# A change to a kernel

A Trainium2 kernel in raw Bass for eight cores. Each change is traced through the code before it is run; then its result is given, and at the end why.

## The inputs

From the reference program:

~~~python
D_MODEL = 1024
BATCH = 8
SEQ = 2048
DEPTH = 1
D_MIX = D_MODEL
N_DN_HEADS = 4
DN_HEAD_DIM = 128
D_DN = N_DN_HEADS * DN_HEAD_DIM
D_SC = D_MIX - D_DN
DN_CONV = 4
SC_CONV = 3
CHUNK = 64
D_FF = 4 * D_MODEL
EPS = 1e-6
D_IN = 4 * D_DN + 2 * N_DN_HEADS + 3 * D_SC
SPLIT_OFFSETS = (3 * D_DN, 4 * D_DN, 4 * D_DN + N_DN_HEADS, 4 * D_DN + 2 * N_DN_HEADS,
                 4 * D_DN + 2 * N_DN_HEADS + D_SC, 4 * D_DN + 2 * N_DN_HEADS + 2 * D_SC)
def setup_inputs(seed: int = 0) -> dict:
    key = jax.random.key(seed)
    ks = jax.random.split(key, 20)
    L, D = DEPTH, D_MODEL
    def nrm(k, shape, scale):
        return jax.random.normal(k, shape, jnp.float32) * scale
    def gain(k, shape):
        return 1.0 + 0.02 * jax.random.normal(k, shape, jnp.float32)
    dt = jnp.exp(jax.random.uniform(ks[9], (L, N_DN_HEADS), jnp.float32,
                                    float(np.log(1e-3)), float(np.log(1e-1))))
    return {
        "x": jax.random.normal(ks[0], (BATCH, SEQ, D), jnp.float32),
        "c": jax.random.normal(ks[1], (BATCH, D), jnp.float32),
        "w_ada": nrm(ks[2], (L, D, 6 * D), 0.5 * D ** -0.5),
        "b_ada": nrm(ks[3], (L, 6 * D), 0.01),
        "pre_mix_norm_w": gain(ks[4], (L, D)),
        "post_mix_norm_w": gain(ks[5], (L, D)),
        "w_in": nrm(ks[6], (L, D, D_IN), D ** -0.5),
        "dn_conv_w": nrm(ks[7], (L, DN_CONV, 3 * D_DN), DN_CONV ** -0.5),
        "dn_a_log": jnp.log(jax.random.uniform(ks[8], (L, N_DN_HEADS), jnp.float32, 1.0, 16.0)),
        "dn_dt_bias": dt + jnp.log(-jnp.expm1(-dt)),
        "dn_norm_w": gain(ks[10], (L, DN_HEAD_DIM)),
        "sc_conv_w": nrm(ks[11], (L, SC_CONV, D_SC), SC_CONV ** -0.5),
        "w_out": nrm(ks[12], (L, D_MIX, D), D_MIX ** -0.5),
        "pre_ffn_norm_w": gain(ks[13], (L, D)),
        "post_ffn_norm_w": gain(ks[14], (L, D)),
        "w_ff1": nrm(ks[15], (L, D, D_FF), D ** -0.5),
        "w_ff2": nrm(ks[16], (L, D_FF, D), D_FF ** -0.5),
    }
~~~

## The kernel

This version passes the check below. Parts that the changes do not touch are left out, as marked.

~~~python
import contextlib
import numpy as np
import ml_dtypes
import concourse.bass as bass
import concourse.mybir as mybir
from concourse.bass_utils import run_bass_kernel_spmd
F32 = mybir.dt.float32
BF16 = mybir.dt.bfloat16
ALU = mybir.AluOpType
AF = mybir.ActivationFunctionType
NCORES = 8
SEQ = 2048
D = 1024
DIN = 3592
NH = 4
DH = 128
DFF = 4096
EPS = 1e-6
NT = SEQ // 128
GT = 4
NGR = NT // GT
GTOK = GT * 128
NEG = -1e9
WIN_C0 = [0, 512, 1024, 1536, 2056, 2568, 3080]
WIN_Q, WIN_Z, WIN_B, WIN_C, WIN_H = 0, 3, 4, 5, 6
GATE_C0 = 2048
TB = 2
NG = NT // TB
NHS = 8
NBLK = NG * 4
NPRE = 4
NACC = 3
DN_STEPS = 25
def v4(ap):
    return ap.rearrange("p (h n) -> p h n", h=4)
def bc_inner(col4):
    return col4.unsqueeze(2).to_broadcast([128, 4, 128])
def bc_mid(m):
    return m.unsqueeze(1).to_broadcast([128, 4, 128])
class Ticks:
    def __init__(self):
        self.parts = [{}, {}, {}]
        self.now = 0
        self.small = set()
    def room(self, lag):
        while any(self.now + lag + d in self.small for d in (-1, 0, 1)):
            lag += 1
        self.small.add(self.now + lag)
        return lag
    def put(self, part, lag, step):
        self.parts[part].setdefault(self.now + lag, []).append(step)
    def listed(self):
        end = max(max(p) for p in self.parts if p) + 1
        return [s for n in range(end) for p in self.parts for s in p.get(n, [])]
def spread(items, a, b):
    return [(a + (b - a) * (i + 0.5) / len(items), it) for i, it in enumerate(items)]
def order_a():
    tk = Ticks()
    def half(kind, idx, part, second):
        tk.put(0, 0, (kind, idx, part, second))
        if not second:
            return
        if kind == "q":
            g, c = idx // 12, idx % 12
            tk.put(1, 0, ("q", idx, 0, 2))
            for j in range(3):
                tk.put(1, 1 + j, ("q", idx, 0, 3 + j))
            tk.put(1, 4, ("q", idx, 0, 6))
            tk.put(1, 5, ("q", idx, 0, 7))
            if c < 8 and c % 2 == 1:
                tk.put(1, 6, ("ssq", g * 4 + c // 2, 0, 0))
                tk.put(1, tk.room(7), ("ssq", g * 4 + c // 2, 0, 1))
            if c == 7:
                for k in range(3):
                    tk.put(1, 10 + k, ("gb", g, 0, k))
                lag = tk.room(13)
                for k in range(3):
                    tk.put(1, lag + k, ("gb", g, 0, 3 + k))
        elif kind == "z":
            tk.put(1, 0, ("z", idx, 0, 2))
            tk.put(1, 0, ("z", idx, 0, 3))
        elif kind == "sc":
            tk.put(1, 0, ("sc", idx, part, 2))
            if part == 1:
                for j in range(3):
                    tk.put(1, 1 + j, ("sc", idx, 1, 3 + j))
        elif kind == "op":
            tk.put(1, 0, ("op", idx, part, 2))
            tk.put(1, 1, ("op", idx, part, 3))
    def ln_group(g, at, gap):
        for p in range(2):
            t0 = g * GT + 2 * p
            base = at + p * 4 * gap
            for a in range(2):
                for k in range(3):
                    tk.put(1, base + a * gap + k, ("ln", t0 + a, 0, k))
            tk.put(1, base + 2 * gap + 2, ("ht", t0 // 2, 0, 0))
            tk.put(0, base + 2 * gap + 3, ("ht", t0 // 2, 0, 1))
    def place(t, k):
        if t == NT - 3:
            return t * DN_STEPS / 2.0 + k * 0.72
        if t == NT - 1:
            return t * DN_STEPS / 2.0 - 6.5 + k * 0.8
        return t * DN_STEPS / 2.0 + k
    delta = sorted([(place(t, k), t, k) for t in range(NT) for k in range(DN_STEPS)])
    ln_group(0, 0, 3)
    tk.now += 22
    at, ready, cur, since = 0, [], None, 0
    for r in range(NGR + 1):
        more = r < NGR
        tk.now += 1
        units = []
        if more:
            tk.put(0, 0, ("gates", r, 0, 0))
            tk.small.add(tk.now)
            units += spread([("q", r * 12 + c, 0) for c in range(12)], 0, 0.85)
        if r > 0:
            ss = []
            for i in range(4 * r - 4, 4 * r):
                ss += [("sc", i, 0), ("sc", i, 1), ("z", i, 0), ("sc", i, 2)]
            units += spread(ss, 0, 0.9)
        units = [it for _, it in sorted(units)]
        if r + 1 < NGR:
            ln_group(r + 1, 2, 6 if r > 0 else 3)
        ada = [("ada", j, 0, 0) for j in range(4, 12)] if r == 1 else []
        side = [[("lnb", t, 0, k)] for t in range(TB) for k in range(7)] if not more else []
        if side:
            side.append([("lnb", t, 0, 7) for t in range(TB)] + [("h2", 0, 0, 0)])
        n_dn = 0 if r == 0 else len([d for d in delta if d[0] < r * 50 or not more])
        n_tick = 2 * (len(units) + (8 if r > 1 else 2))
        start, t0 = at, tk.now
        while units or cur or at < n_dn or ada or side or (ready and not more):
            n = tk.now - t0
            if cur:
                half(*cur, 1)
                cur = None
            else:
                late = any(u[0] == "sc" for u in units)
                due = [x for x in ready if x[0] <= tk.now and not (x[1][1] // GT == r - 1 and (late or r == 1))]
                if due and (not units or since >= 3) and not any(tk.now + d in tk.small for d in range(3)):
                    cur, since = due[0][1], 0
                    ready.remove(due[0])
                elif units:
                    cur, since = units.pop(0), since + 1
                if cur:
                    half(*cur, 0)
            if ada and n % 7 == 4:
                tk.put(1, tk.room(0), ada.pop(0))
            if side and n >= 6 and not (units and side[0][0][1] > 0):
                for step in side.pop(0):
                    tk.put(1, 0, step)
            want = 2 * (n + 1) if not more else (n + 1) * (n_dn - start) // n_tick
            left = 2
            while at < n_dn and at - start < want and left > 0:
                _, t, k = delta[at]
                tk.put(2, 0, ("dn", t, 0, k))
                at += 1
                left -= 1
                if k == DN_STEPS - 1:
                    ready += [(tk.now + 3, ("op", t, nh)) for nh in range(2)]
            tk.now += 1
        if r == 0:
            tk.now += 8
    return tk.listed()
def order_b():
    out = []
    side_ln = [[("lnb", t, 0, k) for t in range(g * TB, g * TB + TB) for k in range(8)] + [("h2", g, 0, 0)] for g in range(NG)]
    out += [("ff1", 0, p, 0) for p in range(NHS // 2)]
    for b in range(NBLK):
        g = b // 4
        if b + 1 < NBLK:
            out += [("ff1", b + 1, p, 0) for p in range(NHS // 2)]
        for u in range(4):
            out.append(("ff2", b, u, 0))
            if b % 4 == 3 and u % 2 == 1:
                out += [("epi", g, u // 2, k) for k in range(5)]
            elif b % 4 < 3 and g + 1 < NG and not (b % 4 == 0 and u < 2):
                out += side_ln[g + 1][:2]
                side_ln[g + 1] = side_ln[g + 1][2:]
    assert not any(side_ln[1:])
    return out
OA = order_a()
OB = order_b()
RING = {}
for _s in OA:
    if (_s[0] in ("q", "z", "sc", "op") and _s[3] == 0) or _s[0] in ("gates", "ada") or (_s[0] == "ssq" and _s[3] == 1) or (_s[0] == "gb" and _s[3] == 3):
        RING[_s[:3]] = 4 + len(RING)
RING_USER = {n: key for key, n in RING.items()}
RING_DONE = {}
for _s in OA:
    if _s[:3] in RING and not (_s[0] in ("q", "z", "sc", "op") and _s[3] != 1) and not (_s[0] == "ssq" and _s[3] != 1) and not (_s[0] == "gb" and _s[3] != 3):
        RING_DONE[_s[:3]] = 5 + len(RING_DONE)
assert len(RING_DONE) == len(RING)
PRE_USE = {}
for _s in OA:
    if (_s[0] in ("q", "z") and _s[3] == 2) or (_s[0] == "sc" and _s[2:] == (0, 2)):
        PRE_USE[_s[:2]] = len(PRE_USE)
PRE_USER = {n: key for key, n in PRE_USE.items()}
ACC_USE = {}
for _s in OA:
    if (_s[0] == "q" and _s[3] == 2) or (_s[0] == "sc" and _s[2:] == (1, 3)):
        ACC_USE[_s[:2]] = len(ACC_USE)
ACC_USER = {n: key for key, n in ACC_USE.items()}
T0_USE = [(_s[0], _s[1]) for _s in OA if (_s[0] == "ht" and _s[3] == 0) or (_s[0] == "dn" and _s[3] == 24) or (_s[0] == "lnb" and _s[3] == 7 and _s[1] % 2 == 0)]
T1_USE = [(_s[0], _s[1]) for _s in OA if (_s[0] == "ht" and _s[3] == 0) or (_s[0] == "dn" and _s[3] == 2) or (_s[0] == "lnb" and _s[3] == 7 and _s[1] % 2 == 0)]
SM_AT = {}
for _s in OA:
    if _s[0] == "gates" or (_s[0] == "ssq" and _s[3] == 1) or (_s[0] == "gb" and _s[3] == 3):
        SM_AT[_s[:2]] = len(SM_AT) + 1
PE_MARKS = ["gr", "tr", "mk", "kk", "qk", "x0"]
for _k in range(1, 7):
    PE_MARKS += ["y%d" % _k] + (["x%d" % _k] if _k < 6 else []) + ["w%d" % _k]
PE_MARKS += ["s1", "pr", "o", "s3", "tro"]
ACT_MARKS = ["egr", "DT", "X0"]
for _k in range(1, 7):
    ACT_MARKS += (["X%d" % _k] if _k < 6 else []) + ["W%d" % _k]
ACT_MARKS += ["vn", "sq", "Sb", "oc"]
DVE_MARKS = ["vk", "qke", "BT", "att", "W0"] + ["Y%d" % _k for _k in range(1, 7)] + ["r", "S", "ov", "on", "onz"]
POOL_MARKS = ["grep", "dg", "pw"]
PE_AT = {m: i + 1 for i, m in enumerate(PE_MARKS)}
ACT_AT = {m: i + 1 for i, m in enumerate(ACT_MARKS)}
DVE_AT = {m: i + 1 for i, m in enumerate(DVE_MARKS)}
POOL_AT = {m: i + 1 for i, m in enumerate(POOL_MARKS)}
PD_FILLS = ["gr", "kk", "qk", "x0"]
for _k in range(1, 7):
    PD_FILLS += ["y%d" % _k] + (["x%d" % _k] if _k < 6 else []) + ["w%d" % _k]
PD_FILLS += ["s1", "pr", "o", "s3"]
PD_FREED = {"gr": ("act", "DT"), "kk": ("dve", "BT"), "qk": ("dve", "att"), "x0": ("act", "X0"),
            "s1": ("dve", "r"), "pr": ("act", "vn"), "o": ("dve", "on"), "s3": ("dve", "S")}
for _k in range(1, 7):
    PD_FREED.update({"y%d" % _k: ("dve", "Y%d" % _k), "x%d" % _k: ("act", "X%d" % _k), "w%d" % _k: ("act", "W%d" % _k)})
PD_NO = {m: i for i, m in enumerate(PD_FILLS)}
FF_AT = [("sc", NT - GT, 0, 2), ("z", NT - GT, 0, 2), [s for s in OA if s[0] == "sc" and s[2:] == (2, 2)][-1], ("dn", NT - 1, 0, 8)]
def build_program():
    nc = bass.Bass("TRN2", target_bir_lowering=False)
    def din(name, shape, dt=F32):
        return nc.dram_tensor(name, list(shape), dt, kind="ExternalInput").ap()
    x_d = din("x", [SEQ, D])
    ccol_d = din("ccol", [128, 8])
    wada_d = din("w_ada", [D, 6 * D]).rearrange("(kc p) n -> p kc n", p=128)
    badac_d = din("b_ada_col", [128, 6, 8])
    bada_d = din("b_ada", [6 * D])
    wprec_d = din("w_pre_col", [128, 8])
    wpreffnc_d = din("w_preffn_col", [128, 8])
    wpost_d = din("w_post", [D])
    wpostffn_d = din("w_postffn", [D])
    win_d = din("w_in", [D, DIN]).rearrange("(kc p) n -> p kc n", p=128)
    cw_d = din("dn_conv_col", [128, 12, 4])
    alog_d = din("dn_a_log", [NH])
    dtb_d = din("dn_dt_bias", [NH])
    nw_d = din("dn_norm_w", [DH]).rearrange("(p o) -> p o", o=1)
    scw_d = din("sc_conv_col", [128, 4, 3])
    wout_d = din("w_out", [D, D]).rearrange("(kc p) n -> p kc n", p=128)
    wff1_d = din("w_ff1", [D, DFF]).rearrange("(kc p) n -> p kc n", p=128)
    wff2_d = din("w_ff2", [DFF, D]).rearrange("(fc p) n -> p fc n", p=128)
    identb_d = din("ident_bf", [128, 128], BF16)
    tri_d = din("tri", [128, 128])
    masks_d = din("masks", [128, 8, 128], BF16)
    out_d = nc.dram_tensor("out", [SEQ, D], F32, kind="ExternalOutput").ap()
    st = contextlib.ExitStack()
    with st:
        TOTAL = 212736
        arena_t = st.enter_context(nc.sbuf_tensor("arena", [128, TOTAL // 2], BF16))
        class Arena:
            def __init__(self, base, size):
                self.base, self.size, self.cur = base, size, 0
            def alloc(self, nbytes, dt=BF16):
                nbytes = (nbytes + 15) // 16 * 16
                assert self.cur + nbytes <= self.size, (self.cur, nbytes, self.size)
                off = self.base + self.cur
                self.cur += nbytes
                ap = arena_t[:, off // 2:(off + nbytes) // 2]
                return ap.bitcast(F32) if dt == F32 else ap
        P_SZ, R1_SZ, R3_SZ, A_SZ = 16 * 1024, 64 * 1024, 34 * 1024, 64 * 1024
        BS_SZ = TOTAL - (P_SZ + R1_SZ + R3_SZ + A_SZ)
        R1_BASE, R3_BASE, A_BASE, BS_BASE = P_SZ, P_SZ + R1_SZ, P_SZ + R1_SZ + R3_SZ, P_SZ + R1_SZ + R3_SZ + A_SZ
        AP_ = Arena(0, P_SZ)
        R1 = arena_t[:, R1_BASE // 2:R3_BASE // 2]
        R3 = arena_t[:, R3_BASE // 2:A_BASE // 2]
        RA = arena_t[:, A_BASE // 2:BS_BASE // 2]
        WIN_BYTES = 8 * DIN * 2
        A1t = Arena(R1_BASE + WIN_BYTES, R1_SZ - WIN_BYTES)
        AA = Arena(A_BASE, A_SZ)
# ... lines 284 to 286 left out
        pbanks = [st.enter_context(nc.psum_tensor("pb%d" % i, [128, 512], F32)) for i in range(6)]
        pbanks = [t[:, :] for t in pbanks]
        ptbs = [st.enter_context(nc.psum_tensor("ptb%d" % i, [128, 1024], BF16)) for i in range(2)]
        ptbs = [t[:, :] for t in ptbs]
        PD = [pbanks[2:4], pbanks[4:6]]
# ... lines 292 to 326 left out
        hT3 = AA.alloc(8 * GTOK * 2).rearrange("p (k n) -> p k n", k=8)
        hTs = [ocatT[:, :, (g + 1) * GTOK:(g + 2) * GTOK] for g in range(NGR - 1)] + [hT3]
        wst2 = [hT3, wout_r[:, 4096:8192].rearrange("p (k n) -> p k n", k=8)]
        xin2 = wout_r[:, 2048:4096].bitcast(F32)
        PREB = (GTOK + 3) * 4
        PRE = [AA.alloc(PREB, F32) for _ in range(2)]
        ACC = [AA.alloc(GTOK * 4, F32) for _ in range(2)]
        late_r = AA.alloc(12 * GTOK * 2)
        qkvT.append(late_r.rearrange("p (c n) -> p c n", c=12))
        Sst = AA.alloc(2048, F32)
        XN = [ABt.alloc(2048) for _ in range(2)]
        xin = ABt.alloc(4096, F32)
        PRE.append(ABt.alloc(PREB, F32))
        PRE.append(A1t.alloc(PREB, F32))
        ACC.append(A1t.alloc(GTOK * 4, F32))
        SQ_r = A1t.alloc(2 * GTOK * 2)
        SQ = SQ_r.rearrange("p (c n) -> p c n", c=2)
        gx, ax, ss = A1t.alloc(128, F32), A1t.alloc(128, F32), A1t.alloc(128, F32)
        Lk, GG = A1t.alloc(64, F32), A1t.alloc(128, F32)
        class Group:
            def __init__(self):
                self.gl, self.vks = ABs.alloc(128, F32), ABs.alloc(128, F32)
                self.bd, self.egl, self.qeps = ABs.alloc(64, F32), ABs.alloc(64, F32), ABs.alloc(64, F32)
        GRP = [Group(), Group()]
        halo = ABs.alloc(12 * 3 * 4, F32).rearrange("p (c j) -> p c j", c=12)
        halo2 = ABs.alloc(4 * 2 * 4, F32).rearrange("p (c j) -> p c j", c=4)
        SCOL = [ABs.alloc(16, F32) for _ in range(4)]
        class Set:
            def __init__(self, ar, ay):
# ... lines 356 to 367 left out
                self.oc = ABs.alloc(48, F32)
        set_base = A_BASE + AA.cur
        DNS = [Set(AA, AA), Set(AA, A1t)]
        XE = [late_r[:, i * 2048:(i + 1) * 2048].bitcast(F32) for i in range(3)]
        XE += [Arena(set_base + i * 4096, 4096).alloc(4096, F32) for i in range(5)]
        assert set_base + 5 * 4096 <= A_BASE + AA.cur
        def x_of(t):
            return XE[t] if t < 8 else xin2 if t in (9, 11) else xin
# ... lines 376 to 378 left out
        XB = [None, None, AB2.alloc(4096, F32), AB2.alloc(4096, F32)]
        hidT = [AB2.alloc(NHS * TB * 128 * 2).rearrange("p (k n) -> p k n", k=NHS) for _ in range(2)]
        XB[0], XB[1] = AB2.alloc(4096, F32), AB2.alloc(4096, F32)
        RT = [AB2.alloc(2048, F32) for _ in range(2)]
        BCL = [ABs.alloc(16, F32) for _ in range(2)]
        BCE = [ABs.alloc(16, F32) for _ in range(2)]
        XN2 = [SQ_r, ACC[2].bitcast(BF16), early.bitcast(BF16)]
        ETM = [crep_r.bitcast(F32), masks_r.bitcast(F32)]
        def xn2_of(t):
            return XN2[min(t, 2)]
        def sem(name):
            return st.enter_context(nc.semaphore(name))
# ... lines 391 to 427 left out
        sc_tap = sem("sc_tap")
# ... lines 429 to 451 left out
        ADA_POS = {0: 1, 1: 0, 3: 3, 4: 2}
        ADA_INC = {0: 1, 1: 2, 2: 2, 3: 1, 4: 2, 5: 2}
        ada_after = np.cumsum([ADA_INC[j // 2] for j in range(12)]).tolist()
        BST_USE = {j: i for i, j in enumerate([4, 5, 10, 11])}
        GBP, GBA = 11, 6
        def ring_done(kind, idx, part):
            return RING_DONE[(kind, idx, part)]
        def ring_bank(kind, idx, part):
            return pbanks[RING[(kind, idx, part)] % 2]
        def pre_of(kind, idx):
            return PRE[PRE_USE[(kind, idx)] % NPRE]
        def acc_of(kind, idx):
            return ACC[ACC_USE[(kind, idx)] % NACC]
        def mark(sems, table, size, t, m):
            return sems[t % 2], t // 2 * size + table[m]
        def pe_mark(t, m):
            return mark(d_pe, PE_AT, len(PE_MARKS), t, m)
        def act_mark(t, m):
            return mark(d_act, ACT_AT, len(ACT_MARKS), t, m)
        def dve_mark(t, m):
            return mark(d_dve, DVE_AT, len(DVE_MARKS), t, m)
        def pool_mark(t, m):
            return mark(d_pool, POOL_AT, len(POOL_MARKS), t, m)
        def set_bank(t, m):
            return PD[t % 2][(t // 2 * len(PD_FILLS) + PD_NO[m]) % 2]
        def x_landed(eng, t):
            if t < 8:
                eng.wait_ge(xe_in[t // 2], 32)
            elif t in (9, 11):
                eng.wait_ge(xin_in[1], 16 * (t // 2 - 3))
            else:
                eng.wait_ge(xin_in[0], 16 * (t // 2 - 3 if t < 12 else t - 9))
        def heads():
            return [slice(h * 128, (h + 1) * 128) for h in range(NH)]
# ... lines 486 to 498 left out
        def acc_free(eng, kind, idx):
            n = ACC_USE[(kind, idx)]
            if n < NACC:
                return
            was, j = ACC_USER[n - NACC]
            if was == "q":
                eng.wait_ge(qk_dve, j + 1)
            else:
                eng.wait_ge(sc_dve, j + 1)
        def old_group(eng, g, m):
            if g >= 2:
                for t in (4 * (g - 2) + 2, 4 * (g - 2) + 3):
                    eng.wait_ge(*dve_mark(t, m))
        def pe_program(pe):
            def fill(kind, idx, part):
                n = RING[(kind, idx, part)]
                if n - 2 < 4:
                    pe.wait_ge(ada_dve, ada_after[n - 2])
                    return pbanks[n % 2]
                was, j, at = RING_USER[n - 2]
                if was == "q":
                    pe.wait_ge(tap_act, j + 1)
                elif was == "z":
                    pe.wait_ge(zg_dve, j + 1)
                elif was == "sc":
                    pe.wait_ge((sc_act, sc_ch, sc_dve)[at], j + 1)
                elif was == "op":
                    pe.wait_ge(yo_dve, 2 * j + at + 1)
                elif was == "ada":
                    pe.wait_ge(ada_dve, ada_after[j])
                else:
                    pe.wait_ge(sm_act, SM_AT[(was, j)])
                return pbanks[n % 2]
            def ada(j, ps):
                stg = wst[j] if j < 4 else wst2[j % 2]
                if j < 4:
# ... lines 535 to 546 left out
            def t_free(uses, n, act_side):
                if n == 0:
                    return
                was, j = uses[n - 1]
                if was == "ht":
                    pe.wait_ge(hT_act if act_side else hT_dve, 4 * (j + 1))
                elif was == "dn":
                    pe.wait_ge(*(act_mark(j, "oc") if act_side else dve_mark(j, "vk")))
                else:
                    pe.wait_ge(h2_act if act_side else h2_dve, 4)
            def lnb(t):
                pe.wait_ge(lb_act, 2 * t + 2)
                if t >= 2:
                    pe.wait_ge(h2_act, 4 * (t // 2))
                    pe.wait_ge(h2_dve, 4 * (t // 2))
                elif t == 0:
                    t_free(T0_USE, T0_USE.index(("lnb", 0)), True)
                    t_free(T1_USE, T1_USE.index(("lnb", 0)), False)
                for kc in range(8):
                    at = (kc % 4) * 256 + t % 2 * 128
                    i = pe.transpose(ptbs[kc // 4][:, at:at + 128], xn2_of(t)[:, kc * 128:(kc + 1) * 128], ident)
                i.then_inc(lb_pe, 1)
            pe.wait_ge(cact_dve, 13)
            for j in range(4):
                if j >= 2:
                    pe.wait_ge(ada_dve, ada_after[j - 2])
                ada(j, pbanks[j % 2])
            for kind, idx, part, step in OA:
                if kind == "ht" and step == 0:
                    if idx == 0:
                        pe.wait_ge(const_in[0], 16)
                    pe.wait_ge(ln_act, 4 * idx + 4)
                    t_free(T0_USE, T0_USE.index(("ht", idx)), True)
                    t_free(T1_USE, T1_USE.index(("ht", idx)), False)
                    for a in range(2):
                        for kc in range(8):
                            at = (kc % 4) * 256 + a * 128
                            i = pe.transpose(ptbs[kc // 4][:, at:at + 128], XN[a][:, kc * 128:(kc + 1) * 128], ident)
                    i.then_inc(ht_pe, 1)
                elif kind == "gates":
# ... lines 587 to 590 left out
                    ps = fill(kind, idx, part)
                    for t in range(GT):
                        for kc in range(8):
                            i = pe.matmul(ps[:, t * 8:t * 8 + 8], lhsT=hTs[idx][:, kc, t * 128:(t + 1) * 128], rhs=wgate_s[:, kc, :], start=(kc == 0), stop=(kc == 7))
                    i.then_inc(ring_pe, 1)
                elif kind in ("q", "z", "sc") and step < 2:
                    if kind == "q":
                        g, c, sl = idx // 12, idx % 4, idx % 12 // 4
                    elif kind == "z":
                        g, c, sl = idx // GT, idx % GT, WIN_Z
                    else:
                        g, c, sl = idx // 4, idx % 4, (WIN_C, WIN_H, WIN_B)[part]
# ... lines 603 to 613 left out
                elif kind == "op" and step < 2:
                    if step == 0:
                        if idx == 0:
                            pe.wait_ge(wout_rdy, 2)
                        pe.wait_ge(*act_mark(idx, "oc"))
                        pe.wait_ge(sc_dve, 4 * (idx // GT + 1))
                        fill(kind, idx, part)
                    ps = ring_bank(kind, idx, part)
# ... lines 622 to 625 left out
                elif kind == "ssq" and step == 1:
                    pe.wait_ge(sq_dve, idx + 1)
                    ps = fill(kind, idx, part)
                    for j in range(2):
                        for t in range(GT):
                            i = pe.matmul(ps[:, j * 4 + t:j * 4 + t + 1], lhsT=SQ[:, j, t * 128:(t + 1) * 128], rhs=onesb[:, 0:1])
                    i.then_inc(ring_pe, 1)
                elif kind == "gb" and step == 3:
# ... lines 634 to 637 left out
                    pe.matmul(ps[:, 16:32], lhsT=onesf, rhs=g4).then_inc(ring_pe, 1)
                elif kind == "ada":
                    ada(idx, fill(kind, idx, part))
                elif kind == "lnb" and step == 7:
                    lnb(idx)
                elif kind == "dn":
                    t, g = idx, idx // GT
                    B, inc = DNS[t % 2], d_pe[t % 2]
                    qkv = qkvT[g % 2]
                    cols = slice(t % GT * 128, (t % GT + 1) * 128)
                    def bank(m):
                        n = t // 2 * len(PD_FILLS) + PD_NO[m]
                        if n >= 2:
                            r0, was = divmod(n - 2, len(PD_FILLS))
                            eng, at = PD_FREED[PD_FILLS[was]]
                            pe.wait_ge(*(act_mark if eng == "act" else dve_mark)(2 * r0 + t % 2, at))
                        elif t < 2:
                            pe.wait_ge(ada_dve, ada_after[3])
                        return set_bank(t, m)
# ... lines 657 to 746 left out
            for kind, i0, i1, i2 in OB:
                if kind == "lnb" and i2 == 7:
                    lnb(i0)
                elif kind == "ff1":
# ... lines 751 to 758 left out
                    if n < 2:
                        pe.wait_ge(yo_dve, 2 * NT)
                    else:
                        pe.wait_ge(relu_act, n - 1)
# ... lines 763 to 788 left out
        def act_program(act):
# ... lines 790 to 793 left out
            def lnb(t, k):
                xb, xn2 = XB[t % 4], xn2_of(t)
                bc = BCL[t % 2]
                if k == 4:
                    act.wait_ge(lb_dve, 5 * t + 5)
                    act.activation(out=xn2, in_=xb, func=AF.Square, accum_out=bc[:, 2:3]).then_inc(lb_act, 1)
                elif k == 6:
                    act.wait_ge(lb_pool, 4 * t + 4)
                    act.activation(out=xn2, in_=xb, func=AF.Identity, scale=bc[:, 3:4]).then_inc(lb_act, 1)
            def h2(g):
                act.wait_ge(lb_pe, TB * (g + 1))
                for kc in range(4):
                    act.activation(out=yT[:, kc, g * 256:(g + 1) * 256], in_=ptbs[0][:, kc * 256:(kc + 1) * 256], func=AF.Identity,
                                   bias=modc[:, 3, kc:kc + 1], scale=modc[:, 2, kc:kc + 1]).then_inc(h2_act, 1)
            for kind, idx, part, step in OA:
# ... lines 809 to 847 left out
                elif kind == "ssq" and step == 1:
                    b = idx % 4
                    act.wait_ge(ring_pe, ring_done(kind, idx, part))
                    if idx >= 4:
                        act.wait_ge(gb_pool, GBP * (idx // 4 - 1) + 9)
                    act.copy(out=ss[:, b * 8:b * 8 + 8], in_=ring_bank(kind, idx, part)[:, 0:8]).then_inc(sm_act, 1)
                elif kind == "gb":
                    G = GRP[idx % 2]
                    if step == 1:
# ... lines 857 to 860 left out
                        act.wait_ge(sm_act, SM_AT[("ssq", 4 * idx + 3)])
                        act.activation(out=Lk.rearrange("p (t h) -> p t h", t=4), in_=ss[:, 16:32].rearrange("p (h t) -> p t h", t=4), func=AF.Ln, bias=EPS).then_inc(gb_act, 1)
                        act.wait_ge(gb_act, GBA * idx + 3)
                        old_group(act, idx, "ov")
# ... lines 865 to 898 left out
                elif kind == "dn":
                    t, g = idx, idx // GT
                    B, G, inc = DNS[t % 2], GRP[g % 2], d_act[t % 2]
                    if step == 1:
                        act.wait_ge(*pe_mark(t, "gr"))
                        act.activation(out=B.egr, in_=set_bank(t, "gr"), func=AF.Exp).then_inc(inc, 1)
                    elif step == 3:
                        act.wait_ge(*pe_mark(t, "mk"))
                        act.wait_ge(gb_pool, GBP * g + 10)
                        for h, hs in enumerate(heads()):
                            c = t % GT * 4 + h
                            i = act.activation(out=B.DT[:, hs], in_=set_bank(t, "gr")[:, hs], func=AF.Exp, bias=G.bd[:, c:c + 1])
                        i.then_inc(inc, 1)
# ... lines 912 to 955 left out
        def dve_program(dve):
# ... lines 957 to 972 left out
            dve.tensor_scalar(out=cwt, in0=cwt, scalar1=0.5, scalar2=None, op0=ALU.mult).then_inc(cact_dve, 1)
            def ada(j, ps):
                vec, half = j // 2, j % 2
                had = ada_after[j] - ADA_INC[vec]
                dve.wait_ge(ring_pe, j + 1 if j < 4 else ring_done("ada", j, 0))
                if vec in (2, 5):
                    Gs = (Gm if vec == 2 else Gf)[:, half * 512:(half + 1) * 512]
# ... lines 980 to 996 left out
            def lnb(t, k):
# ... lines 998 to 1004 left out
                elif k in (2, 3):
                    nh = k - 2
                    hs = slice(nh * 512, (nh + 1) * 512)
                    if nh == 0:
                        dve.wait_ge(lb_pool, 4 * t + 2)
                        if t == 1:
                            dve.wait_ge(sc_dve, 4 * NGR)
                        elif t >= 3:
                            dve.wait_ge(lb_pe, t)
# ... lines 1014 to 1020 left out
            def h2(g):
                dve.wait_ge(lb_pe, TB * (g + 1))
                for kc in range(4, 8):
                    dve.tensor_scalar(out=yT[:, kc, g * 256:(g + 1) * 256], in0=ptbs[1][:, (kc - 4) * 256:(kc - 3) * 256],
                                      scalar1=modc[:, 2, kc:kc + 1], scalar2=modc[:, 3, kc:kc + 1], op0=ALU.mult, op1=ALU.add).then_inc(h2_dve, 1)
            for j in range(4):
                ada(j, pbanks[j % 2])
            for kind, idx, part, step in OA:
                if kind == "ht" and step == 1:
                    g = idx // 2
# ... lines 1031 to 1077 left out
                            dve.tensor_tensor(out=pre[:, 3:3 + GTOK], in0=ring_bank("sc", idx, 1), in1=pre[:, 3:3 + GTOK], op=ALU.mult).then_inc(sc_ch, 1)
# ... lines 1079 to 1090 left out
                        dve.tensor_tensor(out=ocatT[:, 4 + c, g * GTOK:(g + 1) * GTOK], in0=ring_bank("sc", idx, 2), in1=acc_of("sc", idx), op=ALU.mult).then_inc(sc_dve, 1)
                elif kind == "op":
# ... lines 1093 to 1097 left out
                    elif step == 3:
                        u = 2 * idx + part
                        dve.wait_ge(yo_act, u + 1)
                        dve.tensor_copy(out=yT[:, part * 4:(part + 1) * 4, idx * 128:(idx + 1) * 128], in_=v4(ring_bank("op", idx, part))).then_inc(yo_dve, 1)
                elif kind == "ada":
                    ada(idx, ring_bank("ada", idx, 0))
                elif kind == "lnb":
                    lnb(idx, step)
                elif kind == "h2":
                    h2(idx)
                elif kind == "dn":
                    t, g = idx, idx // GT
                    B, G, inc = DNS[t % 2], GRP[g % 2], d_dve[t % 2]
                    qkv = qkvT[g % 2]
                    cols = slice(t % GT * 128, (t % GT + 1) * 128)
                    if step == 2:
                        dve.wait_ge(*pe_mark(t, "tr"))
                        dve.wait_ge(gb_act, GBA * (g + 1))
                        dve.tensor_tensor(out=B.vk.rearrange("p (c n) -> p c n", c=8), in0=ptbs[1].rearrange("p (c n) -> p c n", c=8),
                                          in1=G.vks[:, t % GT * 8:t % GT * 8 + 8].unsqueeze(2).to_broadcast([128, 8, 128]), op=ALU.mult).then_inc(inc, 1)
                    elif step == 3:
                        dve.wait_ge(*act_mark(t, "egr"))
# ... lines 1120 to 1143 left out
                    elif step == 21:
# ... lines 1145 to 1150 left out
                        for h, hs in enumerate(heads()):
                            c = t % GT * 4 + h
                            i = dve.scalar_tensor_tensor(out=Sst[:, hs], in0=Sst[:, hs], scalar=G.egl[:, c:c + 1], in1=set_bank(t, "s3")[:, hs], op0=ALU.mult, op1=ALU.add)
                        i.then_inc(inc, 1)
                    elif step == 22:
                        dve.wait_ge(*act_mark(t, "sq"))
                        dve.wait_ge(gb_pool, GBP * (g + 1))
                        dve.scalar_tensor_tensor(out=B.oc[:, 4:8], in0=B.oc[:, 0:4], scalar=1.0 / DH, in1=G.qeps[:, t % GT * 4:t % GT * 4 + 4], op0=ALU.mult, op1=ALU.add).then_inc(inc, 1)
                    elif step == 23:
                        dve.wait_ge(*pool_mark(t, "pw"))
# ... lines 1161 to 1193 left out
        def pool_program(pool):
# ... lines 1195 to 1216 left out
            def root(out, in_, scale, shift, done, before):
                pool.tensor_scalar(out=out, in0=in_, scalar1=scale, scalar2=shift, op0=ALU.mult, op1=ALU.add).then_inc(done, 1)
                pool.wait_ge(done, before + 1)
                pool.tensor_tensor(out=out, in0=out, in1=nhalf[:, 0:1], op=ALU.pow).then_inc(done, 1)
            def lnb(t, k):
                bc = BCL[t % 2]
                if k == 1:
                    pool.wait_ge(lb_dve, 5 * t + 1)
                    root(bc[:, 1:2], bc[:, 0:1], 1.0 / D, EPS, lb_pool, 4 * t)
                elif k == 5:
                    pool.wait_ge(lb_act, 2 * t + 1)
                    root(bc[:, 3:4], bc[:, 2:3], 1.0 / D, EPS, lb_pool, 4 * t + 2)
            def load_ff1(i):
                pool.dma_start(out=ff1_s[i], in_=wff1_d[:, :, i * 512:(i + 1) * 512]).then_inc(ff1_in[i], 16)
            def load_ff2(i):
                pool.dma_start(out=ff2_s[:, i * 4:(i + 1) * 4, :], in_=wff2_d[:, i * 4:(i + 1) * 4, :]).then_inc(ff2_in[i], 16)
            for kind, idx, part, step in OA:
# ... lines 1234 to 1252 left out
                    pool.tensor_copy(out=pre_of("sc", idx)[:, 1:3], in_=halo2[:, c, :]).then_inc(pre2_head, 1)
# ... lines 1254 to 1256 left out
                    pool.tensor_copy(out=halo2[:, idx % 4, :], in_=pre_of("sc", idx)[:, GTOK + 1:GTOK + 3]).then_inc(halo2_saved, 1)
                elif kind == "gb":
                    G = GRP[idx % 2]
# ... lines 1260 to 1262 left out
                    if step == 0:
# ... lines 1264 to 1269 left out
                        pool.wait_ge(gb_pool, g0 + 2)
                        pool.tensor_scalar(out=ax, in0=gx, scalar1=-1.0, scalar2=0.0, op0=ALU.mult, op1=ALU.max).then_inc(gb_pool, 1)
                        pool.wait_ge(gb_pool, g0 + 3)
                        pool.tensor_scalar(out=gx, in0=gx, scalar1=0.0, scalar2=None, op0=ALU.max).then_inc(gb_pool, 1)
                        pool.wait_ge(gb_pool, g0 + 4)
                        pool.tensor_tensor(out=ax, in0=ax, in1=gx, op=ALU.add).then_inc(gb_pool, 1)
                    elif step == 2:
# ... lines 1277 to 1282 left out
                        pool.wait_ge(sm_act, SM_AT[("ssq", 4 * idx + 3)])
                        pool.tensor_scalar(out=G.qeps.rearrange("p (t h) -> p t h", t=4), in0=ss[:, 0:16].rearrange("p (h t) -> p t h", t=4),
                                           scalar1=EPS * DH, scalar2=EPS * EPS * DH, op0=ALU.mult, op1=ALU.add).then_inc(gb_pool, 1)
                        pool.wait_ge(gb_act, GBA * idx + 4)
                        pool.wait_ge(gb_pool, g0 + 7)
                        pool.tensor_tensor(out=G.bd.rearrange("p (t h) -> p t h", t=4), in0=s8[:, :, 4:8], in1=Lk.rearrange("p (t h) -> p t h", t=4), op=ALU.subtract).then_inc(gb_pool, 1)
                    elif step == 4:
# ... lines 1290 to 1292 left out
                        pool.wait_ge(gb_pool, g0 + 10)
                        pool.tensor_tensor(out=Lk, in0=G.bd, in1=GG[:, 16:32], op=ALU.add).then_inc(gb_pool, 1)
                elif kind == "ada":
                    if idx < 10:
                        pool.wait_ge(ring_pe, ring_done("ada", idx, 0))
                        pool.dma_start(out=wst2[idx % 2], in_=wada_d[:, :, (idx + 2) * 512:(idx + 3) * 512]).then_inc(wst2_in[idx % 2], 16)
                    elif idx == 11:
                        pool.wait_ge(ada_dve, ada_after[11])
                        pool.wait_ge(ln_act, 2 * 12)
                        for i in range(2):
                            pool.dma_start(out=wout_s[:, :, i * 512:(i + 1) * 512], in_=wout_d[:, :, i * 512:(i + 1) * 512]).then_inc(wout_in[i], 16)
                elif kind == "lnb":
                    lnb(idx, step)
                elif kind == "dn":
                    t, g = idx, idx // GT
                    B, G, inc = DNS[t % 2], GRP[g % 2], d_pool[t % 2]
                    if step == 0:
                        pool.wait_ge(gb_pool, GBP * g + 7)
                        if t >= 2:
                            pool.wait_ge(*pe_mark(t - 2, "s3"))
                        else:
                            pool.wait_ge(ln_act, 2 * 8)
                        pool.tensor_copy(out=v4(B.grep), in_=bc_inner(G.gl[:, t % GT * 8:t % GT * 8 + 4])).then_inc(inc, 1)
                    elif step == 4:
                        pool.wait_ge(*dve_mark(t, "BT"))
                        pool.affine_select(out=v4(B.BT), in_=v4(B.BT), pattern=[[0, 4], [1, 128]], compare_op=ALU.not_equal, fill=-1.0, base=0, channel_multiplier=-1).then_inc(inc, 1)
                    elif step == 22:
                        pool.wait_ge(*dve_mark(t, "ov"))
                        pool.tensor_tensor(out=B.oc[:, 8:12], in0=B.oc[:, 4:8], in1=nhalf, op=ALU.pow).then_inc(inc, 1)
                if (kind, idx, part, step) == FF_AT[0]:
                    pool.wait_ge(ring_pe, ring_done("q", 12 * NGR - 1, 0))
                    for i in range(3):
                        load_ff1(i)
                elif (kind, idx, part, step) == FF_AT[1]:
                    for t in range(NT - 8, NT - 4):
                        pool.wait_ge(*pe_mark(t, "qk"))
                        pool.wait_ge(*dve_mark(t, "qke"))
                    load_ff2(0)
                elif (kind, idx, part, step) == FF_AT[2]:
                    pool.wait_ge(sc_dve, 4 * NGR)
                    pool.wait_ge(zg_dve, NT)
                    pool.wait_ge(halo2_saved, 4 * NGR)
                    load_ff1(3)
                    load_ff2(1)
                    load_ff1(4)
                    load_ff1(5)
                    load_ff2(2)
                    load_ff1(6)
                elif (kind, idx, part, step) == FF_AT[3]:
                    for t in range(NT - 4, NT):
                        pool.wait_ge(*pe_mark(t, "qk"))
                        pool.wait_ge(*dve_mark(t, "qke"))
                    load_ff2(3)
            for t in (NT - 2, NT - 1):
                pool.wait_ge(*dve_mark(t, "onz"))
                pool.wait_ge(*act_mark(t, "oc"))
            pool.wait_ge(lb_pe, TB)
            load_ff1(7)
            for i in range(4, 8):
                load_ff2(i)
            for kind, i0, i1, i2 in OB:
                if kind == "lnb":
                    lnb(i0, i2)
                elif kind == "epi" and i2 == 2:
                    t = i0 * TB + i1
                    bc = BCE[t % 2]
                    pool.wait_ge(ep_dve, 5 * t + 1)
                    root(bc[:, 3:4], bc[:, 2:3], 1.0 / D, EPS, ep_pool, 2 * t)
        def sp_program(sp):
            loads = [(ident, identb_d), (tri, tri_d), (masks, masks_d), (nwc, nw_d), (dtb, dtb_d.partition_broadcast(128)),
                     (alog, alog_d.partition_broadcast(128)), (ccol, ccol_d), (cwt, cw_d), (scwt, scw_d), (badac, badac_d), (wnc[:, 0, :], wprec_d), (wnc[:, 1, :], wpreffnc_d)]
            def load_x(t, signal):
                sp.dma_start(out=x_of(t), in_=x_d[t * 128:(t + 1) * 128, :]).then_inc(signal, 16)
            for i in (6, 5, 9, 10, 11, 0):
                sp.dma_start(out=loads[i][0], in_=loads[i][1]).then_inc(const_in[i], 16)
            for t in range(4):
                load_x(t, xe_in[t // 2])
            for i in (7, 4, 1, 3, 8, 2):
                sp.dma_start(out=loads[i][0], in_=loads[i][1]).then_inc(const_in[i], 16)
            for t in range(4, 8):
                load_x(t, xe_in[t // 2])
            load_x(8, xin_in[0])
            load_x(9, xin_in[1])
            def load_b(j):
                vec, half = j // 2, j % 2
                cols = slice(half * 512, (half + 1) * 512)
                sp.dma_start(out=(Gm if vec == 2 else Gf)[:, cols], in_=bada_d[j * 512:(j + 1) * 512].partition_broadcast(128)).then_inc(bst_in[0], 16)
                sp.dma_start(out=bst, in_=(wpost_d if vec == 2 else wpostffn_d)[cols].partition_broadcast(128)).then_inc(bst_in[1], 16)
            for kind, idx, part, step in OA:
                if kind == "ln" and step == 0:
                    if idx == 3:
                        load_b(4)
                    if idx >= 10:
                        sp.wait_ge(ln_act, 2 * (idx if idx >= 13 else idx - 1))
                        load_x(idx, xin_in[1 if idx == 11 else 0])
                elif kind == "ada" and idx in (4, 5, 10):
                    sp.wait_ge(ada_dve, ada_after[idx])
                    load_b({4: 5, 5: 10, 10: 11}[idx])
            sp.wait_ge(ln_act, 2 * NT)
            sp.wait_ge(ht_pe, NT // 2)
            for t in range(4):
                if t == 2:
                    sp.wait_ge(ring_pe, ring_done("op", NT - 1, 1))
                sp.dma_start(out=XB[t], in_=x_d[t * 128:(t + 1) * 128, :]).then_inc(xb_in[t], 16)
            for t in range(NT):
                sp.wait_ge(ep_dve, 5 * (t + 1))
                sp.dma_start(out=out_d[t * 128:(t + 1) * 128, :], in_=XB[t % 4]).then_inc(out_done[t % 4], 16)
                if t + 4 < NT:
                    sp.wait_ge(out_done[t % 4], 16 * (t // 4 + 1))
                    sp.dma_start(out=XB[t % 4], in_=x_d[(t + 4) * 128:(t + 5) * 128, :]).then_inc(xb_in[t % 4], 16)
            for i in range(4):
                sp.wait_ge(out_done[i], 16 * (NT // 4))
        with nc.Block() as block:
            block.tensor(pe_program)
# ... lines 1407 to 1424 left out
def make_in_maps(x, c, w_ada, b_ada, pre_mix_norm_w, post_mix_norm_w, w_in, dn_conv_w, dn_a_log, dn_dt_bias,
# ... lines 1426 to 1442 left out
    for b in range(NCORES):
        m = dict(shared)
        m["x"] = x[b]
        m["ccol"] = f(c[b].reshape(8, 128).T)
        maps.append(m)
    return maps
def kernel(**inputs):
    nc = build_program()
    in_maps = make_in_maps(**inputs)
    res = run_bass_kernel_spmd(nc, in_maps, core_ids=list(range(NCORES)))
    return np.stack([np.asarray(r["out"], dtype=np.float32) for r in res.results], axis=0)
~~~

## The check

Each version is built for the chip and then run in the instruction-level simulator with its race detector on. The run must end, and the outputs must be finite and agree with the reference within bounds. A version can fail by a data race, a semaphore race, a deadlock, NaN or inf, wrong values, a read of memory that it has not written, or a refusal by the build. The simulator fills memory that was never written with NaN and refuses most reads of bytes that still belong to an earlier tile.

## Change 1, to the kernel above

~~~diff
--- before.py
+++ after.py
@@ -31,6 +31,8 @@
 NPRE = 4
 NACC = 3
 DN_STEPS = 25
+GATE_STEP = 23
+START = 0.6
 def v4(ap):
     return ap.rearrange("p (h n) -> p h n", h=4)
 def bc_inner(col4):
@@ -56,6 +58,7 @@
     return [(a + (b - a) * (i + 0.5) / len(items), it) for i, it in enumerate(items)]
 def order_a():
     tk = Ticks()
+    group_at, gate_at, conv_at = {}, {}, {}
     def half(kind, idx, part, second):
         tk.put(0, 0, (kind, idx, part, second))
         if not second:
@@ -67,6 +70,7 @@
                 tk.put(1, 1 + j, ("q", idx, 0, 3 + j))
             tk.put(1, 4, ("q", idx, 0, 6))
             tk.put(1, 5, ("q", idx, 0, 7))
+            group_at[g] = max(group_at.get(g, 0), tk.now + 5)
             if c < 8 and c % 2 == 1:
                 tk.put(1, 6, ("ssq", g * 4 + c // 2, 0, 0))
                 tk.put(1, tk.room(7), ("ssq", g * 4 + c // 2, 0, 1))
@@ -76,11 +80,14 @@
                 lag = tk.room(13)
                 for k in range(3):
                     tk.put(1, lag + k, ("gb", g, 0, 3 + k))
+                group_at[g] = max(group_at[g], tk.now + lag + 2)
         elif kind == "z":
             tk.put(1, 0, ("z", idx, 0, 2))
             tk.put(1, 0, ("z", idx, 0, 3))
+            gate_at[idx] = tk.now
         elif kind == "sc":
             tk.put(1, 0, ("sc", idx, part, 2))
+            conv_at[(idx, part)] = tk.now
             if part == 1:
                 for j in range(3):
                     tk.put(1, 1 + j, ("sc", idx, 1, 3 + j))
@@ -113,12 +120,10 @@
         if more:
             tk.put(0, 0, ("gates", r, 0, 0))
             tk.small.add(tk.now)
-            units += spread([("q", r * 12 + c, 0) for c in range(12)], 0, 0.85)
+            units += spread([("q", r * 12 + c, 0) for c in range(12)], 0, 0.5)
         if r > 0:
-            ss = []
-            for i in range(4 * r - 4, 4 * r):
-                ss += [("sc", i, 0), ("sc", i, 1), ("z", i, 0), ("sc", i, 2)]
-            units += spread(ss, 0, 0.9)
+            units += spread([("z", i, 0) for i in range(4 * r - 4, 4 * r)], 0, 0.7)
+            units += spread([("sc", i, p) for i in range(4 * r - 4, 4 * r) for p in range(3)], 0.15, 1)
         units = [it for _, it in sorted(units)]
         if r + 1 < NGR:
             ln_group(r + 1, 2, 6 if r > 0 else 3)
@@ -126,22 +131,23 @@
         side = [[("lnb", t, 0, k)] for t in range(TB) for k in range(7)] if not more else []
         if side:
             side.append([("lnb", t, 0, 7) for t in range(TB)] + [("h2", 0, 0, 0)])
-        n_dn = 0 if r == 0 else len([d for d in delta if d[0] < r * 50 or not more])
-        n_tick = 2 * (len(units) + (8 if r > 1 else 2))
-        start, t0 = at, tk.now
-        while units or cur or at < n_dn or ada or side or (ready and not more):
+        n_tick = 2 * (len(units) + (8 if r > 1 else 2)) if r > 0 else 44
+        t0 = tk.now
+        while units or cur or ada or side or (more and tk.now - t0 < n_tick) or (not more and (ready or at < len(delta))):
             n = tk.now - t0
             if cur:
                 half(*cur, 1)
                 cur = None
             else:
-                late = any(u[0] == "sc" for u in units)
-                due = [x for x in ready if x[0] <= tk.now and not (x[1][1] // GT == r - 1 and (late or r == 1))]
+                due = [x for x in ready if x[0] <= tk.now and r > 1 and conv_at.get((x[1][1] // GT * 4 + 3, 2), tk.now) < tk.now]
                 if due and (not units or since >= 3) and not any(tk.now + d in tk.small for d in range(3)):
                     cur, since = due[0][1], 0
                     ready.remove(due[0])
-                elif units:
-                    cur, since = units.pop(0), since + 1
+                else:
+                    can = [u for u in units if u[0] != "sc" or u[2] < 2 or conv_at.get((u[1], 1), tk.now) + 2 <= tk.now]
+                    if can:
+                        cur, since = can[0], since + 1
+                        units.remove(cur)
                 if cur:
                     half(*cur, 0)
             if ada and n % 7 == 4:
@@ -149,18 +155,18 @@
             if side and n >= 6 and not (units and side[0][0][1] > 0):
                 for step in side.pop(0):
                     tk.put(1, 0, step)
-            want = 2 * (n + 1) if not more else (n + 1) * (n_dn - start) // n_tick
+            aim = 50 * (r - START) + 50.0 * (n + 1) / n_tick if more else 999
             left = 2
-            while at < n_dn and at - start < want and left > 0:
+            while at < len(delta) and delta[at][0] < aim and left > 0:
                 _, t, k = delta[at]
+                if group_at.get(t // GT, tk.now) >= tk.now or (k == GATE_STEP and gate_at.get(t, tk.now) >= tk.now):
+                    break
                 tk.put(2, 0, ("dn", t, 0, k))
                 at += 1
                 left -= 1
                 if k == DN_STEPS - 1:
                     ready += [(tk.now + 3, ("op", t, nh)) for nh in range(2)]
             tk.now += 1
-        if r == 0:
-            tk.now += 8
     return tk.listed()
 def order_b():
     out = []
@@ -230,7 +236,7 @@
 for _k in range(1, 7):
     PD_FREED.update({"y%d" % _k: ("dve", "Y%d" % _k), "x%d" % _k: ("act", "X%d" % _k), "w%d" % _k: ("act", "W%d" % _k)})
 PD_NO = {m: i for i, m in enumerate(PD_FILLS)}
-FF_AT = [("sc", NT - GT, 0, 2), ("z", NT - GT, 0, 2), [s for s in OA if s[0] == "sc" and s[2:] == (2, 2)][-1], ("dn", NT - 1, 0, 8)]
+FF_AT = [("q", 12 * NGR - 1, 0, 2), ("z", NT - GT, 0, 2), [s for s in OA if s[0] == "sc" and s[2:] == (2, 2)][-1], ("dn", NT - 1, 0, 8)]
 def build_program():
     nc = bass.Bass("TRN2", target_bir_lowering=False)
     def din(name, shape, dt=F32):
~~~

### Trace

1. Hunks in order.
 - Constants: `GATE_STEP = 23`, `START = 0.6`.
 - `order_a`: dicts `group_at`, `gate_at` and `conv_at` are filled in `half`; no buffer is touched.
 - `units`: q spread over 0 to 0.5, z over 0 to 0.7, sc over 0.15 to 1. This moves ring, PRE and ACC use order.
 - Main loop: no `n_dn`; a new loop condition, a new `due` test for op, and a new `can` test for sc part 2.
 - dn emission: paced by `aim`, held by `group_at` and `gate_at`. dn now begins in the group's own round.
 - The 8-tick pad after round 0 is removed.
 - `FF_AT[0]`: from `("sc", 12, 0, 2)` to `("q", 47, 0, 2)`. This is the place of Pool's first three `load_ff1` calls.

2. Tables. RING, RING_DONE, PRE_USE, ACC_USE, T0_USE, T1_USE and SM_AT are all rebuilt from OA, so their counts follow the new order by construction. Among the places that assume an order without deriving it are the four `FF_AT` entries and the readiness dicts.

3. Can dn of a group be listed before its last q? `group_at[g] = max(group_at.get(g, 0), tk.now + 5)` only knows the q units seen so far.
 - Round 0: q units are back to back, q7 second at tick 15, so gb ends at 15+13+2 = 30 or later. The last q is at 23. dn begins after 30.
 - Round 1 (n_tick 60): aim exceeds 50 from n=36. q7 is about unit 11, second at n=23, so gb ends at 38 or later. q11 is unit 19, second at n=39, and updates `group_at` before the dn test of that tick. At n=38 the test `>= tk.now` still blocks.
 - Round 3 (n_tick 72): aim passes 150 near n=43. Ops lengthen the q run to about n=50, while gaps between q units hold at most a few units and gb's lag covers the earlier part.
 No harmful opening is found in the trips counted: the two dn steps that can slip in before the last q of round 3, 0 and 1, do not read `qkv`.

4. sc part 2 before its conv? `conv_at.get((u[1], 1), tk.now) + 2 <= tk.now` is false by default. Once it holds, the second half comes at conv+3 or later, and step 5 of part 1 was put at conv+3 first. The closing line is that `can` test.

5. Gate: step 23 waits in the order for `gate_at[t]`, and z idx is a token tile (`zg_dve, j + 1`, NT of them). The `break` holds step 23 until after z. It closes.

6. First write of DNS memory that holds x tiles 3 to 7: Pool's grep has `pool.wait_ge(ln_act, 2 * 8)`. In round 0 ln of tile 7 is listed by tick 14+3+2 = 19 after the round's start, and dn begins after 30. No cycle, and the wait orders the bytes.

7. FF_AT[0]. Pool at q47 step 2 executes `pool.wait_ge(ring_pe, ring_done("q", 12 * NGR - 1, 0))`; PE's second half of q47 is part 0 of the same tick, listed earlier. Nothing later on Pool is needed. It closes.

8. FF_AT[1], z12 in round 4: Pool waits for "qk" and "qke" of tiles 8 to 11. Would Pool still owe grep or the affine select of tile 11? Those are at 137.5 to 141.5, below 150, so not behind group 3's hold, and aim at the end of round 3 is 50·2.4+50 = 170. They are listed well before. No deadlock.

9. FF_AT[2] against FF_AT[3]. FF_AT[2] is the last sc part 2 and waits `sc_dve, 4 * NGR`. FF_AT[3] is dn 15 step 8 and waits only for "qk" and "qke" of tiles 12 to 15 before `load_ff2(3)`. Which is met first by Pool?
 - Before the change, round 4 started at delta 150. Up to and including dn 15 step 8 (187.5−6.5+6.4 = 187.4): 12 steps of tile 11, 25 of 12, 25 of 13, 13 of 14, 9 of 15, which is 84. At two per tick that is n=41, part 2. The last sc is the 16th unit; with an op after every three units there are about five ops, so its second half is at n=41, part 1, or sooner. FF_AT[2] came first.
 - After the change, dn is already near 170 when round 4 starts. From 170: 5 steps of tile 12, 14 of 13, 13 of 14, 9 of 15, which is 41, about n=20.
 - If round 3's hold on group 3 leaves about a dozen steps over, it is about n=27. z13 is the fourth unit, so the gate on tile 13 does not delay this much.
 - The last sc: 16 units alone put it at n=31, and with group 2's eight ops ready (they waited for sc 11 part 2, the end of round 3) at about n=41.
 FF_AT[3] now precedes FF_AT[2] on Pool.

10. Does `load_ff2(3)` need the sc waits? `ff2_s` is declared in left-out lines, so its base is inferred: 32 chunks of 1024 bf16 are 65536 bytes, exactly `A_SZ`, and ff1 fills R1 likewise. Piece 3 is then bytes 24576 to 32768 of region A.
 - Let X be AA's cursor before hT3. hT3 is 8192, two PRE 2·2064, two ACC 4096, so ACC[0] and ACC[1] are X+12320 to X+16416, followed by `late_r`.
 - Bounds on X: piece 0 is loaded at z12 while hT3 is still read for z13 to z15, so X is at least 8192. `set_base + 5*4096` must fit, with set_base = X+30752, so X is at most 14304.
 - Hence ACC's end lies between 24608 and 30720, always inside piece 3. With qkvT[0] first (12288 bytes), ACC is 24608 to 28704, wholly inside.

11. Are those ACC buffers live then? There are 48 q and 16 sc uses; uses 60 to 63 are the four sc of round 4, slots 0, 1, 2, 0. So sc 12, 13 and 15 write ACC[0] or ACC[1], and DVE reads `in1=acc_of("sc", idx)` in part 2, sc 15 last. At FF_AT[3] nothing waits on `sc_dve`; `dve_mark(15, "qke")` is an earlier DVE instruction than sc 15's writes in the new order. The Trainium skill's architecture page says engines are independent and only semaphores order them. So the load's writes and DVE's ACC accesses are unordered.

12. Weighing. Readiness tests, ring tables, FF_AT[0] and FF_AT[1] hold. The one fault is that `load_ff2(3)` lost the program-order shield of FF_AT[2]'s waits and lands on ACC while sc of the last group still uses it. The base of `ff2_s` is inferred from sizes, which leaves some doubt. The forecast is a data race report between Pool's DMA and the sc accumulators.

Verdict before the run: it fails with a data race (chance of passing: 14 in 100).

### Result

The version failed with a data race.

~~~text
RaceCondition: Single-core race (core 0)
WRITE(arena) without proper synchronization with prior op WRITE(arena) that updates ff2_in3 to 16, but this WRITE only waited on ff2_in3 >= 0. The prior op is SDMA packets on SWDGE queue 0 (qPoolDynamic) engines 0,1,2,3,4,5,6,7,8,9,10,11,12,13,14,15 (#26 on engine 0).
Prior Instruction I-13975 :  PL DMACopy out=[dt.bfloat16@arena_set+70656:[[106368, 128], [1024, 4], [1, 1024]]] in=[dt.float32@w_ff2_set+1572864:[[1024, 128], [131072, 4], [1, 1024]]] queue=qPoolDynamic mode=Copy oob_is_err=True cce_op=AluOpType.bypass single_packet=False ant_dge_precooked=False  update:S[ff2_in3]+=16
Current Instruction I-10101 : ACT Activation out=[dt.float32@arena_set+35848:[[53184, 128], [1, 512]]] in=[dt.float32@arena_set+18467:[[53184, 128], [1, 512]], 0, dt.float32@arena_set+3829:[[53184, 128], [1, 1]], 0] func=ActivationFunctionType.Identity  update:S[sc_tap]++1
~~~

## Trying a fix

Steps 9 to 11 found this. I-13975, updating ff2_in3, is `load_ff2(3)`, bytes 141312 to 149504; I-10101's output, byte 143392 onward, is ACC[1], 26656 into region A. FF_AT[3] must follow both dn 15 step 8 and FF_AT[2]; waiting early could block Pool.

~~~diff
--- before.py
+++ after.py
@@ -237,5 +237,6 @@
     PD_FREED.update({"y%d" % _k: ("dve", "Y%d" % _k), "x%d" % _k: ("act", "X%d" % _k), "w%d" % _k: ("act", "W%d" % _k)})
 PD_NO = {m: i for i, m in enumerate(PD_FILLS)}
-FF_AT = [("q", 12 * NGR - 1, 0, 2), ("z", NT - GT, 0, 2), [s for s in OA if s[0] == "sc" and s[2:] == (2, 2)][-1], ("dn", NT - 1, 0, 8)]
+FF_AT = [("q", 12 * NGR - 1, 0, 2), ("z", NT - GT, 0, 2), [s for s in OA if s[0] == "sc" and s[2:] == (2, 2)][-1]]
+FF_AT.append(OA[max(OA.index(FF_AT[2]) + 1, OA.index(("dn", NT - 1, 0, 8)))])
 def build_program():
     nc = bass.Bass("TRN2", target_bir_lowering=False)
~~~

Pool now meets `sc_dve`, `zg_dve` and `halo2_saved` at FF_AT[2] before `load_ff2(3)`. The `+ 1` keeps the two entries distinct, so the `elif` still runs; the `max` keeps the qk and qke waits behind their producers. No space or count changes. The remaining risk is another overlap late in round 4, in left-out buffers, that this report hid. A pass is likely. Chance of passing: 84 in 100.

The patched version passed the check.

The run confirms that placing `load_ff2(3)` behind FF_AT[2] ends the race and that no further fault stops this program; it was not run on a chip. The patch cures the fault. The `+ 1` adds at most the distance to the next listed entry. The patch as a whole gives up the load's overlap with the last sc steps, an overlap that was the race itself. FF_AT[2] in turn has no dn waits of its own: `load_ff2(1)` likely leans on FF_AT[1] coming earlier.

## Why change 1 failed

The rule comes from the Trainium skill's architecture page: engines run in parallel and only semaphores order them. `("dn", NT - 1, 0, 8)` has waits for "qk" and "qke" alone. Before the change, list order protected the load: Pool had already executed `pool.wait_ge(sc_dve, 4 * NGR)`, because the old pacing kept dn 15 step 8 behind the last sc part 2.

A chip could be harmed: weights and convolution sums can overwrite each other.

The trace in hindsight. The forecast before the change was right. Step 9 decided it, and its counts hold when recounted: 5+14+13+9 = 41 and 12+25+25+13+9 = 84. Step 10 guessed the base of `ff2_s` and the bytes before hT3 from sizes; the message bears both out, with X = 12288 and ACC beginning at 24608.

Step 11 is incomplete: "DVE's ACC accesses" leaves out the pair that was reported, an ACT write that updates `sc_tap`, whose lines are left out. Step 12's doubt about the base is settled. The pass of the patched version also covers the readiness tests and the first two `FF_AT` places.

To carry over. When a change reorders generated steps, check each load placed at a named step for waits it obtained only because another entry came earlier on the same queue, and compare its destination bytes with every buffer still in use at the new place.
